# A change to a kernel

A Trainium2 kernel in raw Bass. Each change is traced through the code before it is run; then its result is given, and at the end why.

## The inputs

From the reference program:

~~~python
D_MODEL = 1024
BATCH = 1
SEQ = 256
DEPTH = 1
HEAD_DIM = 64
N_Q_HEADS = 8
N_KV_HEADS = 2
WINDOW = 128
ATT_BLOCK = 128
N_BUCKETS = 32
MAX_DISTANCE = 128
REC_HEADS = 4
REC_KEY_DIM = 128
REC_VAL_DIM = 128
REC_CHUNK = 64
D_FF = 2816
PLE_DIM = 256
EPS = 1e-6
ATT_Q_W = N_Q_HEADS * HEAD_DIM
ATT_KV_W = N_KV_HEADS * HEAD_DIM
REC_K_W = REC_HEADS * REC_KEY_DIM
REC_V_W = REC_HEADS * REC_VAL_DIM
IN_W = ATT_Q_W + 2 * ATT_KV_W + 2 * REC_K_W + 2 * REC_V_W + 2 * D_MODEL
DEPTH_2 = 2
SB_HEADS = 8
SB_HEAD_DIM = 64
SB_WIDTH = SB_HEADS * SB_HEAD_DIM
RW_HEADS = 8
RW_HEAD_DIM = 64
RW_WIDTH = RW_HEADS * RW_HEAD_DIM
RW_DECAY_LORA = 64
RW_AAA_LORA = 64
RW_GATE_LORA = 160
RW_GN_EPS = 64e-5
RW_IN = 3 * RW_WIDTH + RW_DECAY_LORA + RW_AAA_LORA + RW_GATE_LORA
HYB_IN = 3 * SB_WIDTH + RW_IN
HYB_OUT = SB_WIDTH + RW_WIDTH
MLA_HEADS = 16
MLA_NOPE = 64
MLA_ROPE = 32
MLA_V = 64
MLA_Q_RANK = 384
MLA_KV_RANK = 256
MLA_DOWN = MLA_Q_RANK + MLA_KV_RANK + MLA_ROPE
def setup_inputs(seed=0):
    out = dict(first_inputs(seed))
    for name, value in second_inputs(seed + 1).items():
        if name != "x":
            out[name + "_2"] = value
    return out
def setup_inputs(seed=0):
    import zlib
    import numpy as np
    out = dict(_drawn_inputs(seed))
    spreads = {}
    factors = {'rec_norm': 3.056,
     'norm_ple': 5.269,
     'ffn_conv_b_2': 8.0,
     'ple_gate_norm_2': 5.81,
     'rw_w2_2': 3.13,
     'rw_a0_2': 4.102,
     'rw_k_k_2': 4.266,
     'rw_k_a_2': 3.017,
     'rw_ln_w_2': 3.019,
     'rw_ln_b_2': 8.0,
     'mla_q_norm_2': 8.0,
     'mla_kv_norm_2': 5.951}
    for name, (base, spread) in spreads.items():
        noise = np.random.default_rng([zlib.crc32(name.encode()), seed]).standard_normal(out[name].shape)
        drawn = base * np.exp(spread * noise) if base else spread * noise
        out[name] = __import__('jax').numpy.asarray(drawn.astype(out[name].dtype))
    for name, factor in factors.items():
        out[name] = (out[name] * factor).astype(out[name].dtype)
    return out
~~~

## The kernel

This version passes the check below. Parts that the changes do not touch are left out, as marked.

~~~python
from contextlib import ExitStack
import numpy as np
import concourse.bass as bass
from concourse import mybir
F32 = mybir.dt.float32
F32R = mybir.dt.float32r
I32 = mybir.dt.int32
U8 = mybir.dt.uint8
ALU = mybir.AluOpType
ACT = mybir.ActivationFunctionType
AX = mybir.AxisListType
P = 128
SEQ = 256
TT = SEQ // P
D = 1024
KD = D // P
F = 2816
KF = F // P
GROUPS = KF // 2
BAY = 2048
BAYS = 6
# ... lines 22 to 25 left out
class Signal:
    def __init__(self, ctx, nc, name, book, new):
        self.sem = ctx.enter_context(nc.semaphore(name))
        self.name, self.book, self.new, self.count = name, book, new, 0
    def inc(self, *event, by=1):
        self.count += by
        assert (self.name, event) not in self.new, (self.name, event)
        self.new[self.name, event] = self.count
        return self.sem, by
    def at(self, *event):
        if self.book:
            return self.sem, self.book[self.name, event]
        return self.sem, 1
# ... lines 39 to 44 left out
    def at_group(self, i, f, g, *event):
        if not self.book:
            return self.sem, 1
        first = g if g < 4 or g == GROUPS - 1 else 2 + g % 2
# ... lines 49 to 111 left out
    places, at = {}, 0
# ... lines 113 to 128 left out
def lay_out(x):
# ... lines 130 to 140 left out
    for name, at in vector_places().items():
        v = names[name].reshape(-1, min(P, names[name].size))
        cols[0:v.shape[1], at:at + v.shape[0]] = v.T
    hyb, down = x["hyb_w_in_2"][0], x["mla_w_down_2"][0]
# ... lines 145 to 155 left out
    for n, (key, _) in enumerate(MIX_COLUMNS):
        if key[0] == "ri":
            out["mix_in"][n] = evens_first(out["mix_in"][n], 256).reshape(P, -1)
    for n, (key, _) in enumerate(HYB_COLUMNS):
# ... lines 160 to 170 left out
N_CONSTS = 4
# ... lines 172 to 176 left out
def in_halves(t):
    return t.rearrange("p (a b) -> p b a" if len(t.shape) == 2 else "p k (a b) -> p k b a", a=2)
def two_halves(t):
    return t.rearrange("p (a b) -> p a b" if len(t.shape) == 2 else "p k (a b) -> p k a b", a=2)
def back_in_order(t):
    return t.rearrange("p (b a) -> p a b" if len(t.shape) == 2 else "p k (b a) -> p k a b", a=2)
def build(nc, I, scratch, out, book):
    new = {}
    ctx = ExitStack()
    with ctx:
# ... lines 187 to 190 left out
        bay = sb("weight_bays", [P, BAYS, BAY])
        bay_lo = nc.alloc_sbuf_tensor_at("weights_second_parts", [P, BAYS, BAY], F32R, offset=nc.sbuf_base - 4 * BAYS * BAY)
        h = sb("h", [P, KD, SEQ])
        sq = sb("squares", [P, KD, SEQ])
        mixer_lo = nc.alloc_sbuf_tensor_at("mixer_x_second_part", [P, KD, SEQ], F32R, offset=nc.sbuf_base - 4 * KD * SEQ)
        xT = sb("xT", [P, KD, SEQ])
        mixer_hi = nc.alloc_sbuf_tensor_at("mixer_x_first_part", [P, KD, SEQ], F32R, offset=nc.sbuf_base - 4 * KD * SEQ)
        emb = sb("embedding", [P, KD, SEQ])
# ... lines 199 to 208 left out
        pT = sb("pT", [P, 3, 2, SEQ])
# ... lines 210 to 215 left out
        def carve_split(at, name, *shape):
            end = at + int(np.prod(shape))
            assert end <= ARENA, end
            return nc.alloc_sbuf_tensor_at(name, [P, *shape], F32R, offset=arena_byte + 4 * at), end
# ... lines 220 to 227 left out
        hidT, at = carve(0, 2, 2, SEQ)
        gatev, at = carve(at, 2, 2, SEQ)
        gluT, at = carve(at, 2, 2, SEQ)
        glu2, at = carve(at, 2, 2, SEQ)
# ... lines 232 to 239 left out
        ps = ctx.enter_context(nc.psum_tensor("ps", [P, 8, 512], F32))
        column = vector_places()
        def col(name, j=0):
            if name == "norm_ffn1":
                return first_gains[:, j:j + 1]
            return cols[:, column[name] + j:column[name] + j + 1]
        chunks, plan = {}, []
        def chunk(key, view, rows=slice(0, P)):
# ... lines 248 to 254 left out
        def ffn_chunks(f):
            first = len(chunks)
# ... lines 257 to 261 left out
        for n, (key, _) in enumerate(MIX_COLUMNS):
# ... lines 263 to 270 left out
        for key in (("wk", 0), ("wk", 1), ("wr", 0), ("wr", 1), "lora_in"):
            flat_chunk(key, hyb_in[key])
        flat_chunk("lora_in_tail", I["lora_in_tail"][0])
        for key in (("wv", 0), ("wv", 1), ("sq", 0)):
# ... lines 275 to 277 left out
        for key in (("sq", 1), ("sk", 0), ("sk", 1), ("sv", 0), ("sv", 1)):
# ... lines 279 to 299 left out
        consts_in = signal("constants_in")
# ... lines 301 to 308 left out
        h_ready = signal("h_ready")
# ... lines 310 to 319 left out
        emb_p = signal("embedding_projected")
        emb_a = signal("embedding_kept")
# ... lines 322 to 326 left out
        second_halves, _ = carve(8192, 2, 2, SEQ)
# ... lines 328 to 335 left out
        w_hi_ready = signal("weights_first_part_ready")
        w_lo_d = signal("weights_second_part_by_vector")
# ... lines 338 to 345 left out
        rqT, at = carve(0, RH, SEQ)
        kT, at = carve(at, RH, SEQ)
        fT, at = carve(at, RH, SEQ)
        bT, at = carve(at, RH, SEQ)
        vR, at = carve(at, TT, 512)
        zT, at = carve(at, 2, RH, SEQ)
        orec, _ = carve(at - 2 * RH * SEQ, TT, 512)
        osq, _ = carve(at - RH * SEQ, TT, 512)
        AT, at = carve(at, 3, RH, P)
        sgT, at = carve(at, RH, SEQ)
        akT, at = carve(at, 2, SEQ)
        gT, at = carve(at, 16, SEQ)
        att_hi, at = carve_split(at, "attended_first_part", 4, SEQ)
        rec_hi, at = carve_split(at, "recurrent_first_part", 4, SEQ)
        att_lo, _ = carve_split(at, "attended_second_part", 4, SEQ)
        aqT, at = carve(at, 4, SEQ)
        av, at = carve(at, TT, P)
        sc, at = carve(at, AH, 384)
        pbT, at = carve(at, 4, 384)
        assert at <= ARENA - 2 * BAY
        vT = pbT[:, 0, 0:SEQ]
        bias, at = carve(22528, AH, 384)
        late_hi, _ = carve_split(ARENA - 2 * BAY, "gate_weights_first_parts", 2, BAY)
        mT, _ = carve(0, KD, SEQ)
        rec_lo, _ = carve_split(19712, "recurrent_second_part", 4, SEQ)
        rows_hi = {("att_proj", 0): late_hi[:, 0], ("att_proj", 1): late_hi[:, 1],
                   ("rec_proj", 0): carve_split(2048, "rec_proj_first_parts_0", BAY)[0][:], ("rec_proj", 1): carve_split(17664, "rec_proj_first_parts_1", BAY)[0][:],
                   ("mix_out", 0): late_hi[:, 0], ("mix_out", 1): late_hi[:, 1],
                   ("mix_out", 2): carve_split(4096, "mix_out_first_parts_2", BAY)[0][:], ("mix_out", 3): carve_split(6144, "mix_out_first_parts_3", BAY)[0][:]}
# ... lines 375 to 380 stand in the diff
        den = sb("softmax_sum", [P, AH, 2])
        esink = sb("sink_exp", [P, AH, 2])
        sinkb = sb("sinks", [P, AH])
        lbc = sb("lower_bound", [P, RH])
# ... lines 385 to 410 left out
        pgate, _ = carve(0, KD, SEQ)
        sqg, _ = carve(4096, KD, SEQ)
        outb, _ = carve(4096, TT, D)
# ... lines 414 to 429 left out
        G, _ = carve(0, 2, 8, 4, P)
        pfT, at = carve(0, 15, SEQ + 1)
# ... lines 432 to 435 left out
        dm0, at = carve(at, RWT, SEQ)
        aT, at = carve(at, RWT, SEQ)
        kk, at = carve(at, RWT, SEQ)
        ktmp, at = carve(at, RWT, SEQ)
        at = max(at, 8192)
        xm, at = carve(at, 15, SEQ)
        obT = xm[:, 0:4]
        bonus = xm[:, 4:8]
        AR, at = carve(at, RWT, 2, 2, P)
        Bk, at_k = carve(at, RWT, SEQ)
        Kk, at_k = carve(at_k, RWT, SEQ)
        M1, _ = carve(at, 4, 4, HALF)
        at = at_k
        at += 16 * P
        YX, at = carve(at, 4, 4, P)
        rs, _ = carve(at - 2048 - 2048, 8, 64)
        us, _ = carve(at - 2048 - 2048 + 512, 8, 64)
        s0, _ = carve(14080, RWT, 2, 64)
        yv, _ = carve(at - 2048 - 2048 + 1024, 2, 8, 64)
        qaT, at = carve(at, 4, SEQ)
        kaT, at = carve(at, 4, SEQ)
        va, at = carve(at, TT, 512)
        lsp, at = carve(at, 2, 2, 384)
        wst, at = carve(at, 2, 2, 384)
        ysq, _ = carve(at - 3072, 2, 8, 64)
        oa_hi, oa_lo = mixer_hi[:, 0:4], mixer_hi[:, 4:8]
        ob_hi, _ = carve_split(20480, "recurrent_outputs_first_part", 4, SEQ)
        ob_lo, _ = carve_split(21504, "recurrent_outputs_second_part", 4, SEQ)
# ... lines 464 to 472 left out
        row_heads, _ = carve(12544, RWT, P)
        heads_in = signal("row_heads_in")
        key_rows, _ = carve(13056, SEQ)
# ... lines 476 to 498 left out
        hyb_hi, _ = carve_split(16128, "hybrid_weights_first_parts", 2, BAY)
        hyb_hi0, _ = carve_split(23296, "first_hybrid_weights_first_parts", BAY)
        esq0, _ = carve(20224, KD, SEQ)
# ... lines 502 to 518 left out
        cl_hi, at = carve_split(0, "latent_first_part", 5, SEQ)
        cl_lo, at = carve_split(at, "latent_second_part", 5, SEQ)
        qtok, at = carve(at, TT, MH, QH)
        ktok2, at = carve(at, TT, MH, QH)
        assert at <= 10240
        qkT, at = carve(10240, 3, 2, SEQ)
        msc, at = carve(at, 6, 384)
        mpb, at = carve(at, 4, 384)
        assert at <= 16384
        vtk, at = carve(16384, TT, MH, 64)
        rt, at = carve(at, 4, TT * MH * 16)
        mo_hi, at = carve_split(at, "mla_output_first_part", KD, SEQ)
        mlsq, at = carve(at, 5, SEQ)
        esq, at = carve(at, KD, SEQ)
        krT, at = carve(at, SEQ)
        krot, at = carve(at, TT, 32)
        down_hi, _ = carve_split(4096, "downward_weights_first_parts", 2, BAY)
# ... lines 536 to 544 left out
        def mla_o_views(n):
            raw = bay[:, chunks["mla_o", n] % BAYS]
# ... lines 547 to 602 left out
        def bay_view(key, offset, shape):
            b = bay[:, chunks[key] % BAYS, offset:offset + int(np.prod(shape))]
            return b.rearrange("p (a b) -> p a b", a=shape[0]) if len(shape) == 2 else b
# ... lines 606 to 609 left out
        def used_up_to(key, i=None):
            n = chunks[key] + 1
            return used.sem, n if i is None else i * BAYS + n
        def wait_weights(eng, key, i=None):
            c = chunks[key]
            count = 16 * (c // BAYS + 1)
            eng.wait_ge(landed[c % BAYS].sem, count if i is None else i * 16 + count)
# ... lines 617 to 629 left out
        def split_views(f, kind, g):
            c = ffn_chunk(kind, g)
            raw = bay[:, chunks[f, c] % BAYS]
# ... lines 633 to 644 left out
        def _(sp):
# ... lines 646 to 649 left out
                sp.dma_start(pT[:], I["pT"]).then_inc(consts_in.sem, 16)
# ... lines 651 to 661 left out
            for kind, key, *rest in plan:
# ... lines 663 to 668 left out
                def group_load(n, i=None):
# ... lines 670 to 672 left out
                    else:
                        first = (kind == "up") * GROUPS + g
# ... lines 675 to 699 left out
        def _(pe):
            def weights(key, i=None):
                c = chunks[key]
                count = 16 * (c // BAYS + 1)
                pe.wait_ge(landed[c % BAYS].sem, count if i is None else i * 16 + count)
# ... lines 705 to 739 left out
            def add_squares_behind(stage, q):
                n = key_after(stage)
                if n == "mla" and q < PAIRS - 1:
# ... lines 743 to 745 left out
                if n == "hyb":
# ... lines 747 to 753 left out
                for c in range(factors):
                    for t in range(TT):
                        mm = nc.tensor.matmul(ps[:, b, c * SEQ + t * P:c * SEQ + (t + 1) * P], ones[:, 0:P], diag[:, 2 * c + t], start=True, stop=True)
                mm.then_inc(*spread_p.inc(n))
# ... lines 758 to 770 stand in the diff
                    through(mm, key)
            def embedding_kept(eng, stage, q):
                eng.wait_ge(*emb_a.at(stage, q))
            by_halves = (in_halves(x_hi[:]), in_halves(x_lo[:]))
# ... lines 775 to 789 left out
            def half_features(f, kind, half, dst, hi, lo):
                ks = range(4 * half, 4 * half + 4)
                event = ("half",) if half == 0 else ()
                pe.wait_ge(*w_hi_ready.at(f, 0, kind, 0, *event))
# ... lines 794 to 803 left out
                pe.wait_ge(*w_lo_d.at(f, 0, kind, 0, *event))
# ... lines 805 to 824 left out
            def ffn(f):
                def into_hidden(g, i=None):
# ... lines 827 to 835 left out
                    if g == 0:
                        wait_split(pe, (w_hi_ready, w_lo_d), f, "gate", 0)
                        through(first_features(f, [ps[:, 4 + j, 0:SEQ] for j in range(2)], *parts["gate"], False), gate)
                        wait_split(pe, (w_hi_ready,), f, "up", 0)
                        split_features(ps[:, 4, SEQ:2 * SEQ], *parts["up"], 0, wait_rests=lambda: wait_split(pe, (w_lo_d,), f, "up", 0))
# ... lines 841 to 843 left out
                    for n, key in enumerate((gate, up)):
                        kind = ("gate", "up")[n]
                        wait_split(pe, (w_hi_ready,), f, kind, g, i)
# ... lines 847 to 916 left out
            def wait_mix(m, rests=True):
                pe.wait_ge(*w_hi_ready.at(MIX_CHUNKS[m]))
# ... lines 919 to 921 left out
            def wait_rests(key):
                pe.wait_ge(*w_lo_d.at(key))
# ... lines 924 to 942 left out
            def wait_hyb(m):
                pe.wait_ge(*w_hi_ready.at(HYB_CHUNKS[m]))
# ... lines 945 to 961 left out
            def project_features(name, first, second, b0, bank_free=None):
                for n in range(2):
                    hi, lo = (t.rearrange("p (a b) -> p a b", a=2) for t in rows_views((name, n))[1:])
                    pe.wait_ge(*w_hi_ready.at(name, n))
                    pe.wait_ge(*w_lo_d.at(name, n))
                    for tile in range(KD):
                        if bank_free and n == 0 and tile % 2 == 0:
                            pe.wait_ge(*bank_free(tile // 2))
                        dst = ps[:, b0 + tile // 2, tile % 2 * SEQ:(tile % 2 + 1) * SEQ]
                        for m, (w, x) in enumerate(((hi, first), (lo, first), (hi, second))):
                            for j in range(2):
                                mm = nc.tensor.matmul(dst, w[:, j, tile * P:(tile + 1) * P], in_halves(x[:, 2 * n + j]), start=(n + j + m + tile % 2 == 0),
# ... lines 974 to 977 left out
            def whole_x(n):
                for q in range(PAIRS):
                    pe.wait_ge(*x_d.at(n, q))
            def mix1():
# ... lines 982 to 990 stand in the diff
                mix_features(3, 3)
                for n in range(2):
                    pe.wait_ge(*proj_a.at("rf", n))
                    mix_tokens(4 + n, n)
# ... lines 995 to 1109 left out
                            mm.then_inc(*acc_ready.inc("mix1", tile // 2))
# ... lines 1111 to 1145 left out
            def hyb():
# ... lines 1147 to 1396 left out
                for n in range(4):
                    hi, lo = (t.rearrange("p (a b) -> p a b", a=2) for t in hyb_out_views(n)[1:])
                    first, second, at = (oa_hi, oa_lo, 2 * n) if n < 2 else (ob_hi, ob_lo, 2 * n - 4)
# ... lines 1400 to 1415 left out
                            mm.then_inc(*acc_ready.inc("hyb", tile // 2))
# ... lines 1417 to 1441 left out
                        mm.then_inc(*acc_ready.inc("mla", tile // 2))
                if tiles[-1] == KD - 1:
                    through(mm, ("mla_o", n))
            def mla():
# ... lines 1446 to 1607 left out
        def _(act):
# ... lines 1609 to 1637 left out
            def split_weights(f, g, i=None, which=slice(0, None)):
                for kind, of in split_steps(g)[which]:
                    raw, hi, _ = split_views(f, kind, of)
                    c = ffn_chunk(kind, of)
                    wait_weights(act, (f, c), i)
                    if c >= HI_BAYS:
                        act.wait_ge(*used_up_to((f, c - HI_BAYS), i))
                    nc.scalar.activation(hi, raw, ACT.Copy).then_inc(*w_hi_ready.inc(f, g, kind, of - g))
                    if g >= 2 and kind == "up":
                        split_hidden(f, g - 1, i, g, "before")
            def keep_second_halves(f, g, i, kind):
                n = int(kind == "up")
                act.wait_ge(*used_up_to((f, ffn_chunk(kind, g)), i))
                nc.scalar.activation(two_halves(second_halves[:, n]), back_in_order(ps[:, 4 + 2 * n:6 + 2 * n, SEQ:2 * SEQ]), ACT.Copy).then_inc(*second_half_kept.inc(f, g, kind))
# ... lines 1652 to 1683 left out
            def keep(dst, b, key, *event, func=ACT.Copy):
                act.wait_ge(*used_up_to(key))
# ... lines 1686 to 1700 left out
            def prep(m):
                raw, hi, _ = mix_views(m)
                wait_weights(act, MIX_CHUNKS[m])
                if m < 3:
                    act.wait_ge(*used_up_to(("ffn1", 3 * GROUPS - 3 + m)))
                elif m < len(MIX_SLOT):
                    act.wait_ge(*used_up_to(MIX_CHUNKS[m - (3 if m < 12 else 2)]))
                elif m < len(MIX_SLOT) + 2:
                    act.wait_ge(*att_d.at("biased", AH - 1))
                else:
                    act.wait_ge(*used_up_to(MIX_CHUNKS[m - 2]))
                nc.scalar.activation(hi, raw, ACT.Copy).then_inc(*w_hi_ready.inc(MIX_CHUNKS[m]))
# ... lines 1713 to 1718 stand in the diff
                embedding("ple1", 4, pairs=(2, 3))
                lower_bound()
                for n in range(2):
                    prep(2 + n)
# ... lines 1723 to 1761 left out
                def first_parts_of_rows(*key):
                    raw, hi, _ = rows_views(key)
                    wait_weights(act, key)
                    nc.scalar.activation(hi, raw, ACT.Copy).then_inc(*w_hi_ready.inc(*key))
                act.wait_ge(*used_up_to(MIX_CHUNKS[-1]))
# ... lines 1767 to 1770 left out
                for t in range(TT):
# ... lines 1772 to 1774 left out
                    nc.scalar.activation(osq[:, t], ps[:, 6 + t], ACT.Square).then_inc(*rec_a.inc("squares", t))
# ... lines 1776 to 1782 left out
                for n in range(2):
                    act.wait_ge(*used_up_to(("att_proj", n)))
                    first_parts_of_rows("mix_out", n)
                for n in range(4):
                    act.wait_ge(*att_d.at("merged", n))
                    p = slice(2 * n, 2 * n + 2)
                    nc.scalar.activation(mixer_hi[:, p], mT[:, p], ACT.Copy).then_inc(*x_hi_a.inc("mix_out", n))
# ... lines 1790 to 1795 left out
                nc.scalar.activation(pbT[:, hd % 4], ps[:, turned_bank(hd), 0:384], ACT.Copy).then_inc(*att_a.inc("turned", hd))
            def keep_embedding(stage, q):
                act.wait_ge(*(emb_p.at(stage, q) if q < PAIRS - 1 else used_up_to((f"{stage}_proj", 0))))
            def embedding(stage, b0, gain=None, pairs=range(PAIRS)):
# ... lines 1800 to 1814 stand in the diff
                if m < 2:
                    act.wait_ge(*used_up_to((FFN_BEFORE["ple20"], 3 * GROUPS - 1)))
                elif m == 2:
                    act.wait_ge(*used_up_to(("ple20_gate", 3)))
                elif m >= 5:
                    act.wait_ge(*used_up_to(MLA_CHUNKS[m - 3]))
                nc.scalar.activation(hi, raw, ACT.Copy).then_inc(*w_hi_ready.inc(MLA_CHUNKS[m]))
            def prep_hyb(m):
                raw, hi, _ = hyb_views(m)
                wait_weights(act, HYB_CHUNKS[m])
                if 0 < m < 3:
                    act.wait_ge(*used_up_to(("ple1_gate", 3)))
                elif m >= 3:
                    act.wait_ge(*used_up_to(HYB_CHUNKS[m - 3]))
                nc.scalar.activation(hi, raw, ACT.Copy).then_inc(*w_hi_ready.inc(HYB_CHUNKS[m]))
            def ple(stage, gain, each_pair):
                def split_gate(n):
                    key = (f"{stage}_gate", n)
                    raw, hi, _ = ple_views(key)
                    wait_weights(act, key)
                    act.wait_ge(*used_up_to((f"{stage}_gate", 0) if n == 3 else (FFN_BEFORE[stage], 3 * GROUPS - 3 + n)))
                    nc.scalar.activation(hi, raw, ACT.Copy).then_inc(*w_hi_ready.inc(key))
                split_gate(0)
                split_gate(1)
                arrive(stage, gain)
# ... lines 1840 to 1847 stand in the diff
                    if n < 3:
                        act.wait_ge(*ple_d.at(stage, n))
                        g = pgate[:, 2 * n:2 * n + 2]
                        nc.scalar.activation(g, g, ACT.Sigmoid).then_inc(*ple_a.inc(stage, n))
# ... lines 1852 to 1859 left out
                if stage == "ple21":
                    for k, event in ((6, ("half",)), (7, ())):
                        act.wait_ge(*h_ready.at("all", 3, *event))
                        nc.scalar.activation(sq[:, k], h[:, k], ACT.Square).then_inc(*squared.inc("all", 3, *event))
                        ins = nc.scalar.activation(xT[:, k], h[:, k], ACT.Copy, scale=col("final_norm", k))
# ... lines 1865 to 1867 left out
            def hyb():
                prep_hyb(1)
                act.dma_start(row_heads[0:8], I["row_heads"]).then_inc(heads_in.sem, 16)
                prep_hyb(2)
# ... lines 1872 to 1877 stand in the diff
                    act.wait_ge(*used_up_to(key))
                    if key == ("wk", 0):
                        act.wait_ge(*mix_g.at("zero"))
                    nc.scalar.activation(two_halves(pfT[0:rows, tile:tile + tiles, 1:]),
                                         back_in_order(ps[0:rows, b, 0:tiles * SEQ].rearrange("p (a b) -> p a b", a=tiles)), ACT.Copy).then_inc(*rw_in.inc(key))
                def keep_stick(name, n, b, dst, scale=1.0):
                    act.wait_ge(*used_up_to((name, n)))
                    src = ps[:, b].rearrange("p (a b) -> p a b", a=2)
                    if name != "sv":
                        dst, src = two_halves(dst), back_in_order(src)
                    nc.scalar.activation(dst, src, ACT.Copy, scale=scale).then_inc(*stick_in.inc(name, n))
# ... lines 1889 to 1914 left out
                for key, dst, b, bias_name, event in (("w2", lw, 4, "w0", "decay"), ("a2", aT, 6, "a0", "rate")):
                    act.wait_ge(*used_up_to(key))
# ... lines 1917 to 1925 left out
                nc.scalar.activation(sfac[:], sfac[:], ACT.Exp, scale=-KAPPA).then_inc(*pre_a.inc("exps"))
# ... lines 1927 to 1951 left out
                def stick_weights(g):
                    act.wait_ge(*stick_p.at("sums", g))
                    nc.scalar.activation(wst[:, g % 2], ps[:, STICK_BANK[g]:STICK_BANK[g] + 2, 0:384], ACT.Exp).then_inc(*stick_a.inc("weights", g))
# ... lines 1955 to 1990 left out
                def squares_of_outputs(c):
                    act.wait_ge(*sol_d.at("centred", c))
                    nc.scalar.activation(ysq[:, c], yv[:, c], ACT.Square).then_inc(*sol_a.inc("squares", c))
# ... lines 1994 to 1996 left out
                def first_parts_of_rows(n):
                    raw, hi, _ = hyb_out_views(n)
                    wait_weights(act, ("hyb_out", n))
                    act.wait_ge(*sol_p.at("y", n // 2))
                    nc.scalar.activation(hi, raw, ACT.Copy).then_inc(*w_hi_ready.inc("hyb_out", n))
# ... lines 2002 to 2014 left out
                act.wait_ge(*rot_d.at("angles"))
                nc.scalar.activation(cosv[:], cosv[:], ACT.Sin)
                nc.scalar.activation(sinv[:], sinv[:], ACT.Sin).then_inc(*rot_a.inc("rot"))
            def mla():
# ... lines 2019 to 2024 stand in the diff
                for n in range(3):
                    act.wait_ge(*used_up_to(("down", n)))
                    prep_mla(3 + n)
                    tiles = range(2 * n, min(2 * n + 2, 5))
                    nc.scalar.activation(two_halves(mlsq[:, 2 * n:2 * n + len(tiles)]),
                                         back_in_order(ps[:, n, 0:SEQ * len(tiles)].rearrange("p (a s) -> p a s", s=SEQ)), ACT.Square)
                    for j in tiles:
                        gain = col("q_norm", j) if j < 3 else col("kv_norm", j - 3)
                        ins = nc.scalar.activation(two_halves(cl_hi[:, j]), back_in_order(ps[:, n, j % 2 * SEQ:(j % 2 + 1) * SEQ]), ACT.Copy, scale=gain)
                    ins.then_inc(*lat_a.inc("c", n))
                nc.scalar.activation(two_halves(krT[0:32]), back_in_order(ps[0:32, 3, 0:SEQ]), ACT.Copy).then_inc(*lat_a.inc("kr"))
# ... lines 2036 to 2040 left out
                def first_parts_of_rows(n, half):
                    raw, hi, _ = mla_o_views(n)
# ... lines 2043 to 2046 left out
                    if (n, half) == (1, 0):
                        act.wait_ge(*sums_p.at("latent"))
                        act.wait_ge(*rb_ready.at("ple21", "e"))
                    if (n, half) == (2, 0):
                        act.wait_ge(*used_up_to(("ukv", 1)))
                    c = slice(half * D, half * D + D)
                    ins = nc.scalar.activation(hi[:, c], raw[:, c], ACT.Copy)
                    ins.then_inc(*(w_hi_ready.inc("mla_o", n) if half else w_hi_ready.inc("mla_o", n, "half")))
# ... lines 2055 to 2088 left out
            for q in range(PAIRS):
                act.wait_ge(*x_in[q].last())
                for k in (2 * q, 2 * q + 1):
                    ins = nc.scalar.activation(x_hi[:, k], h[:, k], ACT.Copy, scale=col("norm_ffn1", k))
                ins.then_inc(*x_hi_a.inc("ffn1", q))
            def first_squares(q):
                nc.scalar.activation(sq[:, 2 * q:2 * q + 2], h[:, 2 * q:2 * q + 2], ACT.Square).then_inc(*squared.inc("ffn1", q))
            def split_half(kind, half):
                raw, hi, _ = split_views("ffn1", kind, 0)
# ... lines 2098 to 2101 left out
                part = slice(half * BAY // 2, (half + 1) * BAY // 2)
                nc.scalar.activation(hi[:, part], raw[:, part], ACT.Copy).then_inc(*w_hi_ready.inc("ffn1", 0, kind, 0, *(() if half else ("half",))))
# ... lines 2104 to 2107 left out
            split_half("up", 0)
            first_squares(2)
            split_half("up", 1)
            first_squares(3)
# ... lines 2112 to 2117 stand in the diff
            embedding("ple1", 4, pairs=(0,))
            mix1()
            act.wait_ge(*used_up_to(("mix_out", 0)))
            split_weights("ffn2", 0)
            arrive("ffn2", "norm_ffn2")
            ffn("ffn2", False, between=rotary_cos_sin)
            ple("ple1", "norm_ple", squares)
            hyb()
            act.wait_ge(*used_up_to(("hyb_out", 0)))
# ... lines 2127 to 2129 left out
            ple("ple20", "ple_gate_norm0", squares)
            mla()
            act.wait_ge(*used_up_to(("mla_o", 0)))
# ... lines 2133 to 2135 left out
            def squares_and_gains(n, q):
                squares(n, q)
                for k in (2 * q, 2 * q + 1):
                    ins = nc.scalar.activation(xT[:, k], h[:, k], ACT.Copy, scale=col("final_norm", k))
# ... lines 2140 to 2143 left out
            for half in range(2):
                nc.scalar.activation(outb[:, 0, half * 512:(half + 1) * 512], bank(half), ACT.Copy, scale=rstd[:, 0:1]).then_inc(*out_a.inc(half))
# ... lines 2146 to 2149 left out
        def _(pool):
# ... lines 2151 to 2165 left out
            def scaled_embedding(stage):
                pool.wait_ge(*rb_ready.at(stage, "e"))
                for q in range(PAIRS):
                    pool.wait_ge(*emb_a.at(stage, q))
# ... lines 2170 to 2176 left out
            def mix1():
                pool.wait_ge(*x_lo_d.at("mix1", PAIRS - 1))
                nc.gpsimd.memset(AT[:], 0.0).then_inc(*rec_g.inc("zero"))
                for n, m in enumerate(LV):
# ... lines 2181 to 2188 left out
                    nc.gpsimd.tensor_tensor(z[:, :, m:2 * m], b[:, :, m:2 * m], mid, ALU.subtract).then_inc(*rec_g.inc("differences", n))
            def hyb():
                pool.wait_ge(*h_ready.at("hyb", PAIRS - 1))
# ... lines 2192 to 2217 left out
                def weights(g):
                    pool.wait_ge(*stick_a.at("weights", g))
                    before(wst[:, g % 2], "weights", g)
# ... lines 2221 to 2235 left out
            def mla():
# ... lines 2237 to 2265 left out
        def _(dve):
# ... lines 2267 to 2322 left out
            def added(key, scale, last):
                def update(q, part):
                    dve.wait_ge(*(acc_ready.at(key, q) if q < PAIRS - 1 else used_up_to(last)))
                    projected = ps[:, MLA_OUT_BANK[q] if key == "mla" else q].rearrange("p (a s) -> p a s", a=2)
                    if key in FFN_STAGES or key in ("mla", "mix1", "hyb"):
                        for k in range(2):
                            ins = v.scalar_tensor_tensor(two_halves(part)[:, k], back_in_order(projected)[:, k], scale, two_halves(part)[:, k], ALU.mult, ALU.add)
                        return ins
                    return v.scalar_tensor_tensor(part, projected, scale, part, ALU.mult, ALU.add)
                return update
            def factors(*n, b, at=0, slot=0):
                dve.wait_ge(*sums_p.at(*n))
                v.tensor_scalar(msq[:, at:at + 2], ps[:, b, 0:2], 1.0 / D, EPS, ALU.mult, ALU.add).then_inc(*mean_ready.inc(*n))
# ... lines 2336 to 2342 left out
            def rest_of_mix(m):
                raw, hi, lo = mix_views(m)
                dve.wait_ge(*w_hi_ready.at(MIX_CHUNKS[m]))
                v.tensor_tensor(lo, raw, hi, ALU.subtract).then_inc(*w_lo_d.inc(MIX_CHUNKS[m]))
            def rest_of_hyb(m):
# ... lines 2348 to 2353 stand in the diff
                dve.wait_ge(*w_hi_ready.at(key))
                v.tensor_tensor(lo, raw, hi, ALU.subtract).then_inc(*w_lo_d.inc(key))
            def rest_of_mla(m):
                raw, hi, lo = mla_views(m)
                dve.wait_ge(*w_hi_ready.at(MLA_CHUNKS[m]))
                v.tensor_tensor(lo, raw, hi, ALU.subtract).then_inc(*w_lo_d.inc(MLA_CHUNKS[m]))
            def split_x(n, gain, b):
                dve.wait_ge(*spread_p.at(n))
                for k in range(KD):
                    ins = v.scalar_tensor_tensor(sq[:, k], h[:, k], gain(k), ps[:, b, 0:SEQ], ALU.mult, ALU.mult)
                    if k % 2:
                        ins.then_inc(*x_d.inc(n, k // 2))
                for q in range(PAIRS):
                    p = slice(2 * q, 2 * q + 2)
                    dve.wait_ge(*x_hi_a.at(n, q))
                    v.tensor_tensor(mixer_lo[:, p], sq[:, p], mixer_hi[:, p], ALU.subtract).then_inc(*x_lo_d.inc(n, q))
            def by_token(t):
                return t.rearrange("p (a b) -> p a b", a=2).unsqueeze(1).to_broadcast([P, 2, 2, P])
            def rest_of_hidden(f, g, i, *event):
                wait_hidden(dve, hid_hi_ready, f, g, i)
                v.tensor_tensor(hid_lo[:, g % 2], hidT[:, g % 2], hid_hi[:, g % 2], ALU.subtract).then_inc(*hid_lo_ready.inc(f, *event))
            def rest_of_weights(f, g, i=None, which=slice(0, None)):
                for kind, of in split_steps(g)[which]:
                    raw, hi, lo = split_views(f, kind, of)
                    dve.wait_ge(*w_hi_ready.at_group(i, f, g, kind, of - g))
                    v.tensor_tensor(lo, raw, hi, ALU.subtract).then_inc(*w_lo_d.inc(f, g, kind, of - g))
            def ffn(f, conv, between=None):
                def group(g, i=None):
# ... lines 2382 to 2387 left out
                    first, second = (hidT[:, s], gpad[:, s, :, 2:2 + SEQ]) if conv else (gluT[:, s], hidT[:, s])
                    columns = {"gate": slice(0, SEQ), "up": slice(SEQ, 2 * SEQ)}
                    def scale(dst, kind):
# ... lines 2391 to 2397 left out
                    if g >= 2:
                        dve.wait_ge(*used_up_to((f, ffn_chunk("out", g - 2)), i))
                    if g in (0, 1, GROUPS - 1):
                        dve.wait_ge(*used_up_to((f, ffn_chunk("up", g)), i))
# ... lines 2402 to 2463 left out
            def mix1():
# ... lines 2465 to 2545 left out
                def rest_of_rows(*key):
                    raw, hi, lo = rows_views(key)
# ... lines 2548 to 2569 left out
                for n in range(2):
                    part = slice(2 * n, 2 * n + 2)
                    dve.wait_ge(*rec_d.at("recT", n))
                    v.tensor_copy(rec_hi[:, part], sgT[:, part]).then_inc(*rec_d.inc("first", n))
                for n in range(2):
                    part = slice(2 * n, 2 * n + 2)
                    dve.wait_ge(*rec_d.at("first", n))
                    v.tensor_tensor(rec_lo[:, part], sgT[:, part], rec_hi[:, part], ALU.subtract).then_inc(*rec_d.inc("rest", n))
                rest_of_rows("rec_proj", 0)
                rest_of_rows("rec_proj", 1)
                def rest_of_merged(n):
                    p = slice(2 * n, 2 * n + 2)
                    dve.wait_ge(*x_hi_a.at("mix_out", n))
                    v.tensor_tensor(mixer_lo[:, p], mT[:, p], mixer_hi[:, p], ALU.subtract).then_inc(*x_lo_d.inc("mix_out", n))
                dve.wait_ge(*att_a.at("gates"))
                for n in range(4):
                    dve.wait_ge(*(att_p.at("att_proj", n) if n < 3 else used_up_to(("att_proj", 1))))
# ... lines 2587 to 2591 left out
                for n in range(4):
                    dve.wait_ge(*(att_p.at("rec_proj", n) if n < 3 else used_up_to(("rec_proj", 1))))
# ... lines 2594 to 2611 left out
            def ple(stage, gain):
# ... lines 2613 to 2618 left out
                if stage != "ple1":
                    dve.wait_ge(*emb_d.at(stage))
                def scale(n):
                    dve.wait_ge(*used_up_to((f"{stage}_gate", n)))
                    v.tensor_tensor(two_halves(pgate[:, 2 * n:2 * n + 2]), back_in_order(ps[:, 4 + n].rearrange("p (a s) -> p a s", a=2)), by_token(rb[:]),
                                    ALU.mult).then_inc(*ple_d.inc(stage, n))
                def add(n):
                    g, part = pgate[:, 2 * n:2 * n + 2], h[:, 2 * n:2 * n + 2]
                    dve.wait_ge(*ple_a.at(stage, n))
                    if stage == "ple1":
                        dve.wait_ge(*emb_a.at(stage, n))
                    step(v.tensor_tensor(g, g, emb[:, 2 * n:2 * n + 2], ALU.mult))
                    v.tensor_tensor(part, part, g, ALU.add).then_inc(*h_ready.inc(key_after(stage), n))
                def scale_last(j):
                    dve.wait_ge(*(used_up_to((f"{stage}_gate", 3)) if j else gate_p.at(stage)))
                    v.tensor_tensor(two_halves(pgate[:, 6 + j]), back_in_order(ps[:, (7, 5)[j], 0:SEQ]), two_halves(rb[:]),
                                    ALU.mult).then_inc(*ple_d.inc(stage, 3, j))
                def add_last(j):
                    g, part = pgate[:, 6 + j], h[:, 6 + j]
                    dve.wait_ge(*ple_a.at(stage, 3, j))
                    if stage == "ple1":
# ... lines 2640 to 2645 stand in the diff
                scale(2)
                add(1)
                scale_last(0)
                add(2)
# ... lines 2650 to 2652 left out
                if stage == "ple1":
                    rest_of_hyb(0)
                if stage == "ple20":
                    rest_of_mla(0)
            def hyb():
                sums = ps[:, 4, 0:4].rearrange("p (t c) -> p c t", c=2)
                dve.wait_ge(*sums_p.at("hyb"))
                v.tensor_scalar(msq[:, 0:2], sums[:, 0], 1.0 / D, EPS, ALU.mult, ALU.add)
                step(v.tensor_scalar(msq[:, 4:6], sums[:, 0], EPS / D, EPS * EPS, ALU.mult, ALU.add))
                v.scalar_tensor_tensor(msq[:, 2:4], sums[:, 1], 1.0 / D, msq[:, 4:6], ALU.mult, ALU.add).then_inc(*mean_ready.inc("hyb"))
                dve.wait_ge(*rstd_ready.at("hyb"))
# ... lines 2664 to 2666 left out
                ins.then_inc(*diag_ready.inc("hyb"))
# ... lines 2668 to 2772 left out
                def rest_of_rows(n):
                    raw, hi, lo = hyb_out_views(n)
# ... lines 2775 to 2823 left out
                for n in range(2):
# ... lines 2825 to 2828 left out
                    part = obT[:, 2 * n:2 * n + 2]
# ... lines 2830 to 2866 left out
            def mla():
# ... lines 2868 to 2873 left out
                def rest_of_latent(n):
                    dve.wait_ge(*lat_a.at("c", n))
                    for j in range(2 * n, min(2 * n + 2, 5)):
                        gain = col("q_norm", j) if j < 3 else col("kv_norm", j - 3)
# ... lines 2878 to 2880 left out
                v.tensor_tensor(mlsq[:, 0], mlsq[:, 0], mlsq[:, 1], ALU.add).then_inc(*lat_d.inc("squares", 0))
# ... lines 2882 to 2913 left out
                def second_parts_of_rows(n, half):
                    raw, hi, lo = mla_o_views(n)
                    c = slice(half * D, half * D + D)
                    dve.wait_ge(*(w_hi_ready.at("mla_o", n) if half else w_hi_ready.at("mla_o", n, "half")))
                    ins = v.tensor_tensor(lo[:, c], raw[:, c], hi[:, c], ALU.subtract)
                    if half:
                        ins.then_inc(*w_lo_d.inc("mla_o", n))
                for i in range(1, MH + LAG_V + 1):
# ... lines 2922 to 2943 left out
                    if hd >= 0 and hd % 2:
                        k = hd // 2
                        dve.wait_ge(*mla_a.at("out", k))
                        v.tensor_tensor(mixer_lo[:, k], ps[:, 2 + k % 2, 0:256], mo_hi[:, k], ALU.subtract).then_inc(*mla_d.inc("out", k))
# ... lines 2948 to 2951 left out
            def entry(f, update, gain):
                rest_of_weights(f, 0)
                arrive(f, update, gain)
# ... lines 2955 to 2959 left out
            for kind in ("gate", "up"):
                raw, hi, lo = split_views("ffn1", kind, 0)
                for half in range(2):
                    event = ("ffn1", 0, kind, 0, *(() if half else ("half",)))
                    part = slice(half * BAY // 2, (half + 1) * BAY // 2)
                    dve.wait_ge(*w_hi_ready.at(*event))
                    v.tensor_tensor(lo[:, part], raw[:, part], hi[:, part], ALU.subtract).then_inc(*w_lo_d.inc(*event))
# ... lines 2967 to 2969 left out
            factors("ffn1", b=0)
            rest_of_weights("ffn1", 1, which=slice(0, 1))
            keep_factors("ffn1", b=1)
            dve.wait_ge(*bias_p.at("t"))
# ... lines 2974 to 2979 stand in the diff
            rest_of_mix(1)
            v.tensor_tensor(lbd[:], cols[:, column["lb0"]:column["lb0"] + RH], cols[:, column["lb1"]:column["lb1"] + RH],
                            ALU.subtract).then_inc(*lb_d.inc("logit"))
            dve.wait_ge(*lb_a.at("lb"))
            v.tensor_scalar(omlb[:], lbc[:], -1.0, 1.0, ALU.mult, ALU.add).then_inc(*lb_d.inc("one_minus"))
            mix1()
            entry("ffn2", added("mix1", 1.0, ("mix_out", 3)), "norm_ffn2")
            ffn("ffn2", False, between=rotary_angles)
            ple("ple1", "norm_ple")
            hyb()
            entry("conv0", added("hyb", 1.0, ("hyb_out", 3)), "conv_norm0")
            ffn("conv0", True)
            ple("ple20", "ple_gate_norm0")
            mla()
            entry("conv1", added("mla", 1.0, ("mla_o", 3)), "conv_norm1")
            ffn("conv1", True)
            ple("ple21", "ple_gate_norm1")
            dve.wait_ge(*sums_p.at("all"))
            v.tensor_scalar(msq[:, 0:2], ps[:, 4, 0:2], 1.0 / D, EPS, ALU.mult, ALU.add).then_inc(*mean_ready.inc("all"))
# ... lines 2999 to 3016 left out
    _, book = program({})
    nc, _ = program(book)
    r = run_bass_kernel_spmd(nc, [{f"in_{n}": a for n, a in arrays.items()}], core_ids=[0])
    return r.results[0]["out"]
~~~

## The check

Each version is built for the chip and then run in the instruction-level simulator with its race detector on. The run must end, and the outputs must be finite and agree with the reference within bounds. A version can fail by a data race, a semaphore race, a deadlock, NaN or inf, wrong values, a read of memory that it has not written, or a refusal by the build. The simulator fills memory that was never written with NaN and refuses most reads of bytes that still belong to an earlier tile.

## Change 1, to the kernel above

~~~diff
--- before.py
+++ after.py
@@ -375,6 +375,11 @@
         def rows_views(key):
             c = chunks[key] % BAYS
             return bay[:, c], rows_hi[key], bay_lo[:, c]
+        pT_parts = {stage: [carve_split(at + n * 2 * SEQ, f"{stage}_p_{part}_parts", 2, SEQ)[0] for n, part in enumerate(("first", "second"))]
+                    for stage, at in (("ple1", 8704), ("ple20", 22272), ("ple21", 8704))}
+        def embedding_views(key):
+            c = chunks[key] % BAYS
+            return bay[:, c], mixer_hi[:].rearrange("p a b -> p (a b)"), bay_lo[:, c]
         mx = sb("score_max", [P, AH, 2])
         mx3 = sb("score_max_by_block", [P, AH, 3])
         nmx = sb("minus_max", [P, AH, 2])
@@ -758,13 +763,16 @@
             def embed(stage, n, b0, pairs):
                 key = (f"{stage}_proj", 0)
                 if 0 in pairs:
-                    weights(key)
-                w = bay_view(key, 0, [2, D])
+                    pe.wait_ge(*w_hi_ready.at(*key))
+                    pe.wait_ge(*w_lo_d.at(*key))
+                hi, lo = (t.rearrange("p (a b) -> p a b", a=2) for t in embedding_views(key)[1:])
+                pT_hi, pT_lo = pT_parts[stage]
                 for q in pairs:
                     for j in (2 * q, 2 * q + 1):
-                        for k in range(2):
-                            mm = nc.tensor.matmul(ps[:, b0 + q, j % 2 * SEQ:(j % 2 + 1) * SEQ], w[:, k, j * P:(j + 1) * P], pT[:, n, k],
-                                                  start=(k == 0), stop=(k == 1))
+                        for m, (w, x) in enumerate(((hi, pT_hi), (lo, pT_hi), (hi, pT_lo))):
+                            for k in range(2):
+                                mm = nc.tensor.matmul(ps[:, b0 + q, j % 2 * SEQ:(j % 2 + 1) * SEQ], w[:, k, j * P:(j + 1) * P], in_halves(x[:, k]),
+                                                      start=(m + k == 0), stop=(m == 2 and k == 1))
                     if q < PAIRS - 1:
                         mm.then_inc(*emb_p.inc(stage, q))
                 if PAIRS - 1 in pairs:
@@ -982,9 +990,9 @@
                 pe.wait_ge(consts_in.sem, 16 * N_CONSTS)
                 embed("ple1", 0, 4, (0,))
                 add_last_pair_first("mix1", 0)
-                embed("ple1", 0, 4, (1,))
+                embed("ple1", 0, 4, (1, 2))
                 spread("mix1", 1)
-                embed("ple1", 0, 4, (2, 3))
+                embed("ple1", 0, 4, (3,))
                 mix_features(0, 0)
                 mix_features(1, 1)
                 mix_features(2, 2)
@@ -1713,6 +1721,8 @@
             def mix1():
                 for q in range(PAIRS):
                     act.wait_ge(*x_d.at("mix1", q))
+                    if q < 2:
+                        act.wait_ge(*(used_up_to(("ple1_proj", 0)) if q else emb_p.at("ple1", 1)))
                     nc.scalar.activation(mixer_hi[:, 2 * q:2 * q + 2], sq[:, 2 * q:2 * q + 2], ACT.Copy).then_inc(*x_hi_a.inc("mix1", q))
                     if q == 0:
                         embedding("ple1", 4, pairs=(1,))
@@ -1800,15 +1810,22 @@
                 for q in pairs:
                     keep_embedding(stage, q)
                     if gain is None:
-                        nc.scalar.activation(emb[:, 2 * q:2 * q + 2], ps[:, b0 + q].rearrange("p (a s) -> p a s", a=2), ACT.Copy).then_inc(*emb_a.inc(stage, q))
+                        nc.scalar.activation(two_halves(emb[:, 2 * q:2 * q + 2]), back_in_order(ps[:, b0 + q].rearrange("p (a s) -> p a s", a=2)), ACT.Copy).then_inc(*emb_a.inc(stage, q))
                         continue
                     if q == 0:
                         act.wait_ge(*sums_p.at({"ple20": "hyb", "ple21": "mla"}[stage]))
-                    sqr = nc.scalar.activation((esq if stage == "ple21" else esq0)[:, 2 * q:2 * q + 2], ps[:, b0 + q].rearrange("p (a s) -> p a s", a=2), ACT.Square)
+                    sqr = nc.scalar.activation(two_halves((esq if stage == "ple21" else esq0)[:, 2 * q:2 * q + 2]), back_in_order(ps[:, b0 + q].rearrange("p (a s) -> p a s", a=2)), ACT.Square)
                     sqr.then_inc(*emb_sq.inc(stage, q))
                     for k in (2 * q, 2 * q + 1):
-                        ins = nc.scalar.activation(emb[:, k], ps[:, b0 + q, k % 2 * SEQ:(k % 2 + 1) * SEQ], ACT.Copy, scale=col(gain, k))
+                        ins = nc.scalar.activation(two_halves(emb[:, k]), back_in_order(ps[:, b0 + q, k % 2 * SEQ:(k % 2 + 1) * SEQ]), ACT.Copy, scale=col(gain, k))
                     ins.then_inc(*emb_a.inc(stage, q))
+            def first_parts_of_embedding(stage, n):
+                key = (f"{stage}_proj", 0)
+                raw, hi, _ = embedding_views(key)
+                act.wait_ge(consts_in.sem, 16 * N_CONSTS)
+                wait_weights(act, key)
+                nc.scalar.activation(pT_parts[stage][0][:], pT[:, n], ACT.Copy)
+                nc.scalar.activation(hi, raw, ACT.Copy).then_inc(*w_hi_ready.inc(*key))
             def prep_mla(m):
                 raw, hi, _ = mla_views(m)
                 wait_weights(act, MLA_CHUNKS[m])
@@ -1840,8 +1857,10 @@
                 split_gate(2)
                 split_gate(3)
                 if stage == "ple1":
+                    first_parts_of_embedding("ple20", 1)
                     prep_hyb(0)
                 if stage == "ple20":
+                    first_parts_of_embedding("ple21", 2)
                     prep_mla(0)
                     prep_mla(1)
                 for n in range(4):
@@ -1872,6 +1891,8 @@
                 embedding("ple20", 0, "ple_norm0", (0,))
                 for q in range(PAIRS):
                     act.wait_ge(*x_d.at("hyb", q))
+                    if q < 2:
+                        act.wait_ge(*(used_up_to(("ple20_proj", 0)) if q else emb_p.at("ple20", 1)))
                     nc.scalar.activation(mixer_hi[:, 2 * q:2 * q + 2], sq[:, 2 * q:2 * q + 2], ACT.Copy).then_inc(*x_hi_a.inc("hyb", q))
                 embedding("ple20", 0, "ple_norm0", range(1, PAIRS))
                 def keep_rw(key, tile, b, tiles=2, rows=P):
@@ -2019,6 +2040,8 @@
                 embedding("ple21", 0, "ple_norm1", (0,))
                 for q in range(PAIRS):
                     act.wait_ge(*x_d.at("mla", q))
+                    if q < 2:
+                        act.wait_ge(*(used_up_to(("ple21_proj", 0)) if q else emb_p.at("ple21", 1)))
                     nc.scalar.activation(mixer_hi[:, 2 * q:2 * q + 2], sq[:, 2 * q:2 * q + 2], ACT.Copy).then_inc(*x_hi_a.inc("mla", q))
                 embedding("ple21", 0, "ple_norm1", (1, 2, 3))
                 prep_mla(2)
@@ -2112,6 +2135,7 @@
             split_weights("ffn1", 0, which=slice(2, None))
             ffn("ffn1", False, between=store_bias, last=load_bias)
             act.wait_ge(cols_in.sem, 16)
+            first_parts_of_embedding("ple1", 0)
             prep(0)
             prep(1)
             arrive("mix1")
@@ -2348,6 +2372,12 @@
                 raw, hi, lo = hyb_views(m)
                 dve.wait_ge(*w_hi_ready.at(HYB_CHUNKS[m]))
                 v.tensor_tensor(lo, raw, hi, ALU.subtract).then_inc(*w_lo_d.inc(HYB_CHUNKS[m]))
+            def rest_of_embedding(stage, n):
+                key = (f"{stage}_proj", 0)
+                raw, hi, lo = embedding_views(key)
+                dve.wait_ge(*w_hi_ready.at(*key))
+                v.tensor_tensor(pT_parts[stage][1][:], pT[:, n], pT_parts[stage][0][:], ALU.subtract)
+                v.tensor_tensor(lo, raw, hi, ALU.subtract).then_inc(*w_lo_d.inc(*key))
             def rest_of_gate(stage, n):
                 key = (f"{stage}_gate", n)
                 raw, hi, lo = ple_views(key)
@@ -2640,6 +2670,10 @@
                         dve.wait_ge(*emb_a.at(stage, 3))
                     step(v.tensor_tensor(g, g, emb[:, 6 + j], ALU.mult))
                     v.tensor_tensor(part, part, g, ALU.add).then_inc(*h_ready.inc(key_after(stage), 3, *(() if j else ("half",))))
+                if stage == "ple1":
+                    rest_of_embedding("ple20", 1)
+                if stage == "ple20":
+                    rest_of_embedding("ple21", 2)
                 scale(0)
                 scale(1)
                 add(0)
@@ -2974,6 +3008,7 @@
             v.tensor_copy(tabd[:], ps[0:AH, 3, 0:384]).then_inc(*bias_d.inc("t"))
             ffn("ffn1", False)
             rest_of_mix(0)
+            rest_of_embedding("ple1", 0)
             arrive("mix1", added("ffn1", 0.5, ("ffn1", 3 * GROUPS - 1)))
             factors("mix1", b=0)
             split_x("mix1", lambda k: col("norm_mix", k), 1)
~~~

### Trace

1. The hunks in order.
 - Views: `pT_parts` puts two 512-column F32R buffers per stage in the arena, at 8704 (ple1, ple21) and 22272 (ple20). `embedding_views` gives bay, `mixer_hi` as 2048 columns, and `bay_lo`.
 - PE `embed`: waits `w_hi_ready` and `w_lo_d` instead of `landed`; three products per k; moving operand through `in_halves`.
 - PE `mix1`: pair 2 (bank 6) moves ahead of `spread`; pair 3 stays behind it.
 - ACT `mix1`, `hyb`, `mla`: new waits before the first two writes of `mixer_hi`.
 - ACT `embedding`: reads undo the interleave. New `first_parts_of_embedding`, called in `ple` for ple20 and ple21 and after ffn1 for ple1.
 - DVE: new `rest_of_embedding`, called at the matching places.

2. Shapes and operand types. `mixer_hi` is [P, 8, 256], flattened to 2048, equal to `BAY` and to the [2, D] weights. `bay_lo` is declared at `nc.sbuf_base - 4 * BAYS * BAY` just after the bays, so it covers the same bytes. `v.tensor_tensor(lo, raw, hi, ALU.subtract)` therefore overwrites raw with the remainder, element for element. ACT has copied raw to hi before that, by `dve.wait_ge(*w_hi_ready.at(*key))`. PE operands hi, lo, pT_hi and pT_lo are all F32R in SBUF and output is F32 PSUM. This closes.

3. First writers. `pT` arrives under `consts_in`; ACT waits `16 * N_CONSTS`, then writes pT_hi and hi, with one increment on the second. The PSUM page of the Trainium skill says the ScalarE and VectorE queues are strict FIFO and that engine-attached increments fire on completion. The kernel already relies on one such increment for a pair: the two `Sin` activations end in one `then_inc`. DVE writes pT_lo and lo and increments on the second. PE waits for both signals only `if 0 in pairs`, and pair 0 is always the first in queue order. Every byte is written before its first read.

4. Is the column order right? `in_halves` streams position 2b+a from token 128a+b. Bank column 2b+a holds that token. `back_in_order` turns it into [a, b], and `two_halves(emb...)` stores it at 128a+b. All three reads (keep, square, scaled keep) are changed alike. No read of the embedding bank among the printed lines keeps the old order. Values close.

5. Accumulation. For one j there are six matmuls, m=0..2 and k=0..1, start at the first and stop at the sixth. Trip j=0 writes columns 0:256 of bank b0. Trip j=1 starts columns 256:512 and clears the bank's bits, but j=0 has no product left to add; the PSUM rule clears bits, not data. Trip j=7 ends pair 3 likewise. The sum is hi·hi + lo·hi + hi·lo; only lo·lo is dropped.

6. Does an early `mixer_hi` write destroy weights still to be read? q=0 writes flat columns 0:512, which are k=0, j=0..3, hence pairs 0 and 1; ACT waits `emb_p.at(stage, 1)`. q=1 writes 512:1024, which are k=0, j=4..7, pairs 2 and 3; ACT waits `used_up_to((stage_proj, 0))`. q=2 and q=3 write the k=1 half behind that same wait. DVE's own read of hi precedes `split_x` on DVE, and ACT waits `x_d`. The two unequal waits match the layout exactly.

7. Is `mixer_hi` idle when the weights go in? Ple1: nothing has used it before mix1. Ple20: the last readers are the `mix_out` matmuls, and ACT has since gone through ffn2, whose chunks follow them. Ple21: the last readers are the `hyb_out` matmuls (`oa_hi`, `oa_lo`), before conv0. Could the ple gates' `x_hi` be the same bytes? Its declaration is left out. In ple21, `squares_and_gains` writes `xT` pairs as h becomes ready, with gate 3 possibly still reading `x_hi`. That indicates a separate buffer.

8. Arena, mix1. 1024 each for rqT, kT, fT, bT and vR reach 5120, zT 7168, AT 8704, sgT 9728. Ple1's parts are exactly sgT. Pool's `memset(AT[:])` ends at 8704 and misses them. sgT takes later projection results, which follow the embedding on PE.
 In ffn1, `second_halves` is 8192:9216, so its "up" half meets pT_hi. ACT wrote that half itself. DVE reads it for the hidden values, and ACT's splitting of the last hidden group would follow that read; the tail of ACT `ffn` is left out. The suspicion has no printed failure.

9. Arena, hyb and mla. hyb: xm 8192:12032, AR to 14080, Kk to 16128, YX 18176:20224, qaT to 21248, kaT to 22272, va 22272:23296. Ple20's parts are exactly va, which is filled from the late `sv` chunks, after `used_up_to(("ple20_proj", 0))` on ACT. `hyb_hi0` begins at 23296 and `esq0` ends at 22272, both touching without overlap. `ob_lo` (21504:22528) is written late.
 mla, taking QH as 96 (its definition is left out): cl_hi and cl_lo to 2560, qtok to 5632, ktok2 to 8704; qkT starts at 10240. Ple21's 8704:9728 is in the gap. `down_hi` is 4096:8192. What else the ffn and ple stages keep near 9216 and 22272 is in lines left out.

10. Deadlock in mix1. ACT after ffn1: embedding parts, `prep(0)`, `prep(1)`, arrive. DVE: `rest_of_mix(0)` waits for prep(0), which follows the embedding parts on ACT, then `rest_of_embedding`, then arrive. PE then runs pair 0, pairs 1 and 2, spread, pair 3. ACT's q=0 wait needs pair 1, already ahead of spread; q=1 needs pair 3, which needs no x. `mix_features` comes after. No cycle.
 Bank 6 for pair 2, taken earlier, held ffn1 "up" results, consumed before the last hidden values that PE's output matmuls awaited; spread uses bank 1.

11. Deadlock in ple. DVE's `rest_of_embedding` stands before `scale(0)`; ACT reaches its part after `split_gate(3)`, which waits only for gate 0 to be used, and then for the chunk to land. Nothing there awaits a DVE scale. If the projection follows the gates, six bays back is an ffn chunk. In hyb and mla the PE lines placing pairs 1 and 3 are left out; nothing printed makes them wait for `mixer_hi`.

12. Weighing. No printed line gives a failure. The riskiest new access is the overwrite of `mixer_hi` columns 0:512 after only pair 1; it closes by `emb_p.at("ple1", 1)`, because those columns are j=0..3 of k=0. The remaining risk is an unseen arena tenant (a race) or an unseen PE order in hyb and mla. Every computed boundary (8704, 9728, 22272, 23296) meets a neighbour's edge exactly. The forecast is a pass.

Verdict before the run: it passes the check (chance of passing: 75 in 100).

### Result

The version passed the check.

## Why change 1 passed

A near version failed with a data race:

~~~text
RaceCondition: Single-core race (core 0)
WRITE(squares) without proper synchronization with prior op READ(mixer_x_second_part_50) which is PE instruction #1352, but this WRITE is only synchronized with PE instructions through #1311.
Prior Instruction I-1366 :  PE Matmult out=[dt.float32@ps_set+2048:[[4096, 128], [1, 256]]] in=[dt.float32r@mixer_x_first_part_51_set+1536:[[2048, 128], [1, 128], [128, 2]], dt.float32r@mixer_x_second_part_50_set:[[2048, 128], [1, 128]]] start_tensor_calc=False stop_tensor_calc=False tile_size=(128, 128) tile_position=(0, 0) 
[cut]
~~~

From that version to this one (the hunks that bear on the fault; 5 others are left out):

~~~diff
--- before.py
+++ after.py
@@ -376,8 +376,9 @@
             c = chunks[key] % BAYS
             return bay[:, c], rows_hi[key], bay_lo[:, c]
-        pT_hi, pT_lo = mixer_hi[:, 4:6], mixer_hi[:, 6:8]
+        pT_parts = {stage: [carve_split(at + n * 2 * SEQ, f"{stage}_p_{part}_parts", 2, SEQ)[0] for n, part in enumerate(("first", "second"))]
+                    for stage, at in (("ple1", 8704), ("ple20", 22272), ("ple21", 8704))}
         def embedding_views(key):
             c = chunks[key] % BAYS
-            return bay[:, c], mixer_lo[:].rearrange("p a b -> p (a b)"), bay_lo[:, c]
+            return bay[:, c], mixer_hi[:].rearrange("p a b -> p (a b)"), bay_lo[:, c]
         mx = sb("score_max", [P, AH, 2])
         mx3 = sb("score_max_by_block", [P, AH, 3])
@@ -1720,6 +1722,6 @@
                 for q in range(PAIRS):
                     act.wait_ge(*x_d.at("mix1", q))
-                    if q == 2:
-                        act.wait_ge(*used_up_to(("ple1_proj", 0)))
+                    if q < 2:
+                        act.wait_ge(*(used_up_to(("ple1_proj", 0)) if q else emb_p.at("ple1", 1)))
                     nc.scalar.activation(mixer_hi[:, 2 * q:2 * q + 2], sq[:, 2 * q:2 * q + 2], ACT.Copy).then_inc(*x_hi_a.inc("mix1", q))
                     if q == 0:
@@ -2392,5 +2394,4 @@
                     if k % 2:
                         ins.then_inc(*x_d.inc(n, k // 2))
-                dve.wait_ge(*used_up_to(({"mix1": "ple1_proj", "hyb": "ple20_proj", "mla": "ple21_proj"}[n], 0)))
                 for q in range(PAIRS):
                     p = slice(2 * q, 2 * q + 2)
~~~

The version holds because the weights' first parts now sit in `mixer_hi`, and each overwrite waits for its readers. The riskiest write, q=0, covers columns 0:512, which are k=0, j=0..3. It waits `emb_p.at("ple1", 1)`. Write q=1 covers 512:1024 and waits `used_up_to(("ple1_proj", 0))`; q=2 and q=3 follow on ACT.

The near version kept those weights in `mixer_lo`, which the allocation offset lays over `sq` ("squares"). Its message names PE I-1366 reading `mixer_x_second_part_50` and `mixer_x_first_part_51_set+1536`, into `ps_set+2048`. That is bank 4, pair 0, j=0, the hi·pT_lo product for k=0. The write was ordered only through PE #1311, before that read, #1352.

The writer is cut. Likely it is the squaring in `arrive("mix1")`, whose body is left out: `split_x` first waits `spread_p`, which PE signals after pair 0 in the orders printed here (the near version's own PE order is left out). The deleted DVE wait stood after the loop that writes `sq`, so it guarded only `mixer_lo` writes. In this version `embed` reads nothing in `sq`; `mixer_hi` overlays `xT`, whose printed writes come only at the end.

The deciding rule, that a write to shared bytes needs an order with earlier reads, comes from the message; the overlay comes from the code.

On a chip. No chip run of this version is shown, and a pass in the simulator leaves that open.

The trace in hindsight. Step 6 decided it: the column split 0:512 and 512:1024, each with its own wait, recounts correctly, as do the arena sums at 8704, 9728, 22272 and 23296.

The trace did not mention that `mixer_lo` overlays `sq`, the near version's hazard; this version does not touch it that way. Step 7 guessed that `x_hi` is separate; steps 8 and 9 rested on left-out arena users and tails, step 10 on unprinted `arrive` and `ffn` bodies, step 11 on unprinted PE order. The pass settles these doubts for the simulator's race detector and build, for this program only.

To carry over. When staged weights are put into a buffer allocated over another one, list every writer under both names and check that each waits for the last matmul reading the bytes it overwrites. A wait placed after an earlier write through the other name does not protect that write.
